# A change to a kernel

A Trainium2 kernel in raw Bass. Each change is traced through the code before it is run; then its result is given, and at the end why.

## The inputs

From the reference program:

~~~python
D_MODEL = 1024
BATCH = 1
SEQ = 256
DEPTH = 1
GRID_W = 64
CTX_LEN = 256
RET_HEADS = 8
RET_QK_DIM = 64
RET_V_DIM = 128
RET_QK_WIDTH = RET_HEADS * RET_QK_DIM
RET_V_WIDTH = RET_HEADS * RET_V_DIM
CHUNK = 128
ROPE_BASE = 10000.0
FOURIER_GROUPS = 4
FOURIER_GROUP_DIM = 128
FOURIER_WIDTH = FOURIER_GROUPS * FOURIER_GROUP_DIM
Q_OFF = 0
K_OFF = Q_OFF + RET_QK_WIDTH
V_OFF = K_OFF + RET_QK_WIDTH
G_OFF = V_OFF + RET_V_WIDTH
F_OFF = G_OFF + RET_V_WIDTH
IN_COLS = F_OFF + FOURIER_WIDTH
N_BRANCHES = 2
FFN_DIM = 2816
CONV_W = 3
N_MOD = 6
EPS = 1e-6
CHUNK_2 = 64
RMS_EPS = 1e-6
RW_HEADS = 8
RW_HEAD_DIM = 64
RW_WIDTH = RW_HEADS * RW_HEAD_DIM
RW_DECAY_LORA = 64
RW_AAA_LORA = 64
RW_GATE_LORA = 128
RW_GN_EPS = 64e-5
ML_HEADS = 4
ML_HEAD_DIM = 128
ML_WIDTH = ML_HEADS * ML_HEAD_DIM
ML_CONV = 4
ML_NORM_EPS = 1e-5
N_BRANCH = 2
PEER_HEADS = 8
PEER_KEYS = 128
PEER_EXPERTS = PEER_KEYS * PEER_KEYS
PEER_QDIM = 256
PEER_HALF = PEER_QDIM // 2
PEER_TOPK = 16
def setup_inputs(seed=0):
    out = dict(first_inputs(seed))
    for name, value in second_inputs(seed + 1).items():
        if name != "x":
            out[name + "_2"] = value
    return out
def setup_inputs(seed=0):
    import zlib
    import numpy as np
    out = dict(_drawn_inputs(seed))
    spreads = {}
    factors = {'b_mod': 2.731,
     'b_branch_gate': 36.556,
     'conv_b': 6.423,
     'norm1_g_2': 2.767,
     'rw_a0_2': 3.164,
     'rw_k_k_2': 64.0,
     'rw_k_a_2': 4.749,
     'rw_gn_w_2': 41.584,
     'rw_gn_b_2': 41.92,
     'ml_conv_q_b_2': 59.304,
     'ml_conv_k_b_2': 63.312,
     'ml_b_i_2': 64.0,
     'ml_norm_w_2': 39.84,
     'gate_b_2': 7.488,
     'norm2_g_2': 25.536,
     'final_g_2': 7.718}
    for name, (base, spread) in spreads.items():
        noise = np.random.default_rng([zlib.crc32(name.encode()), seed]).standard_normal(out[name].shape)
        drawn = base * np.exp(spread * noise) if base else spread * noise
        out[name] = __import__('jax').numpy.asarray(drawn.astype(out[name].dtype))
    for name, factor in factors.items():
        out[name] = (out[name] * factor).astype(out[name].dtype)
    return out
~~~

## The kernel

This version passes the check below. Parts that the changes do not touch are left out, as marked.

~~~python
from contextlib import ExitStack
import numpy as np
import concourse.bass as bass
from concourse import mybir
P = 128
D = 1024
KD = D // P
# ... lines 8 to 15 stand in the diff
ALU = mybir.AluOpType
ACT = mybir.ActivationFunctionType
AX = mybir.AxisListType.X
EXP_HALF = float(np.exp(-0.5))
PAGES = [("mod", 8), ("q", 2), ("k", 2), ("v", 4), ("g", 4), ("f", 2), ("bg", 8), ("ro", 4), ("fo", 2),
         ("wo", 4), ("up", 22), ("dn", 11), ("lora", 1), ("rkv", 6), ("mqk", 4), ("mv", 2), ("mo", 2),
         ("gt", 8), ("pm", 2), ("pr", 2), ("w2", 4), ("wq", 8), ("early", EARLY // 2), ("first", (EARLY - 2) // 2),
         ("peer", 129 - EARLY)]
PAGE = {}
NPAGES = 0
for _name, _n in PAGES:
    PAGE[_name] = NPAGES
    NPAGES += _n
# ... lines 29 to 31 left out
NWHOLE = PAGE["first"] - WHOLE0
def piece_no(p):
    return 2 * (p - SPLIT0) if p < WHOLE0 else 2 * (p - SPLIT0 - NWHOLE)
TURNS = [("q", 2), ("k", 4), ("v", 8), ("g", 4), ("f", 2), ("bg", 8), ("ro", 4), ("fo", 4), ("wo", 4), ("up", 22),
         ("dn", 4), ("lora", 1), ("rkv", 6), ("mqk", 4), ("mv", 2), ("mo", 2), ("if", 1), ("gt", 8), ("pm", 4),
         ("pr", 4), ("w2", 4), ("wq", 8), ("peer", 128)]
TURN = {}
_t = 0
for _name, _n in TURNS:
    TURN[_name] = _t
# ... lines 42 to 63 left out
PCONST = [("ident", 128), ("ones", 128), ("bones", 128), ("iota", 128)]
CP, NP_ = widths(PCONST)
SEMS = """acc_free0 acc_free1 x_in mod_used lo_ready fin_out out_dma c_silu stat1 mod2_step mod2_mm w_if_ready const1_in
 decay_exp decay_m ffn_ready gelu_done gated gated_hi x_new mqk_pad bon_in w_exp rk_ready const2_in gram_sb
 p1_mm mt_ready places place_no placed hi_ready g_mm selt_sb piece_used acc_ready hn_mm hn_sq hn_sqmm
# ... lines 69 to 72 left out
 key_mm selt_ready selt_mm oh_ready row_hot g_sb a_ready experts_done ach hn_cs hn_ln hn_root xfin c_in cols_in
 lg_ready root1 hraw h_hi wctx_arg wctx w_q part_hi decay_arg conv_mid conv_u mqk_conv lf_abs lf_ln mqk_taps
 m_arg m_exp zs_ready kk_root scan_done g_arg g_exp row_square fg_in fin_sq fin_root dch h_new part_in up_chain
 a_chain ret_ready mg_ready y_ready mod2_in0 mod2_in1""".split()
def build(nc, t, out):
    with ExitStack() as ctx:
        S = {n: ctx.enter_context(nc.semaphore(n)) for n in dict.fromkeys(SEMS)}
        loaded = [ctx.enter_context(nc.semaphore(f"page_loaded{i}")) for i in range(RING)]
        acc_free = [S["acc_free0"], S["acc_free1"]]
        B0 = 16512
        SPARE = (SCRATCH + 128 - B0) // 4
# ... lines 84 to 86 left out
        early = place("early", SPARE, [EARLY, L])
# ... lines 88 to 92 left out
        ring = place("ring", 38912, [RING, 2, 8, P])
        piece = place("piece", 45056, [2, 3, 8, P], F32R)
# ... lines 95 to 98 left out
        ps = ctx.enter_context(nc.psum_tensor("ps", [P, 8, 512], F32))
# ... lines 100 to 104 left out
        ident = pc[:, 0:128]
        ones = pc[:, 128:256]
        bones = pc[:, 256:384]
        iota = pc[:, 384:512]
        def c1(name, r=None, **kw):
            v = at(4096 + C1[name][0], C1[name][1])
            return v.rearrange(r, **kw) if r else v
        def c2(name, r=None, **kw):
            v = at(28672 + C2[name][0], C2[name][1])
            return v.rearrange(r, **kw) if r else v
        def w3(off, a, b=L):
            return arena[:, off:off + a * b].rearrange("p (a b) -> p a b", a=a)
        def pair(name, hi, lo, a):
# ... lines 118 to 124 stand in the diff
        mg_r = pair("mg", 22016, 25088, 8)
        ffn_r = pair("ffn", 0, 10752, 22)
        y_r = pair("y", 10752, 12800, 4)
        ym_r = pair("ym", 36864, 37888, 4)
        mg2_r = pair("mg2", 4096, 6144, 8)
        xctx = w3(0, 8)
        sq1 = at(8704, 4096).rearrange("p (k n) -> p k n", k=8)
        gates = w3(8704, 16)
        sg = w3(12800, 8)
        v_tok = w3(14848, 2, 1024)
        qraw = w3(16896, 8)
        qk = w3(18944, 8)
        kc_tok = w3(20992, 2, 512)
# ... lines 138 to 207 left out
        topi = at(12800, 512).rearrange("p (t g n) -> p t g n", t=2, g=16)
        topf = at(13312, 512).rearrange("p (t g n) -> p t g n", t=2, g=16)
        cand = at(13824, 448).rearrange("p (s t n) -> p s t n", s=2, t=2)
        best = at(17920, 256).rearrange("p (t g n) -> p t g n", t=2, g=8)
        posi = at(18176, 256).rearrange("p (t g n) -> p t g n", t=2, g=8)
        place_i = at(18432, 64).rearrange("p (c t n) -> p c t n", c=2, t=2).bitcast(U32)
        place_w = at(18624, 64).rearrange("p (c t n) -> p c t n", c=2, t=2)
        place_eq = [at(off, 1024).rearrange("p (a k j) -> p a k j", a=4, k=16) for off in (19456, 20480)]
        place_f = [at(off, 64).rearrange("p (c t n) -> p c t n", c=2, t=2) for off in (18496, 18560)]
        eqb = at(19456, 2048)
        selv = at(21504, 768).rearrange("p (t c n) -> p t c n", t=2, c=3)
        gsm = at(22272, 64)
        subk = at(28672, 2048).rearrange("p (g n) -> p g n", g=16)
# ... lines 221 to 227 stand in the diff
        gelu_t = at(0, 512, late).rearrange("p (b n) -> p b n", b=2)
        a_r = late_r[:, 768:1792].rearrange("p (c b n) -> p c b n", c=2, b=2)
        fin = at(0, 2048)
        mod = small[:, 0:96].rearrange("p (m c) -> p m c", c=2)
        csil = small[:, 96:112].rearrange("p (k c) -> p k c", c=2)
        gain = small[:, 112:128].rearrange("p (k c) -> p k c", c=2)
        lgpair = small[:, 128:136]
        lgrow = small[:, 136:152]
        wctx = small[:, 152:184].rearrange("p (t n) -> p t n", t=2)
        gain2 = small[:, 184:192]
        wend = small[:, 192:208].rearrange("p (j c) -> p j c", j=4)
        ucol = small[:, 208:216]
        ar2 = at(21024, 2048).rearrange("p (m a n) -> p m a n", m=8, a=2)
# ... lines 241 to 249 left out
        def _(sp):
            def page(p, i=0):
                sp.dma_start(ring[:, p % RING], t["stream"][p + RING * i]).then_inc(loaded[p % RING], 16)
# ... lines 253 to 257 left out
            for p in range(RING, SPLIT0 + RING):
                sp.wait_ge(S["mod_used"], p - RING + 1)
                page(p)
            def pages_split(p0, n, done):
                rounds = n // RING
                with sp.Fori(0, rounds) as i:
                    for u in range(RING):
                        sp.wait_ge(S["lo_ready"], 2 * RING * i + (done + 2 * u + 2))
                        page(p0 + u, i)
                for u in range(RING * rounds, n):
                    sp.wait_ge(S["lo_ready"], done + 2 * u + 2)
                    page(p0 + u)
            pages_split(SPLIT0 + RING, WHOLE0 - SPLIT0, 0)
            for n in range(NWHOLE):
                T = TURN["wq"] + n if n < 8 else TURN["peer"] + 2 * (n - 8) + 1
                sp.wait_ge(acc_free[T % 2], T // 2 + 1)
                page(WHOLE0 + RING + n)
            pages_split(PAGE["first"] + RING, NPAGES - PAGE["first"] - RING, 2 * (WHOLE0 - SPLIT0))
# ... lines 276 to 280 left out
        def _(pool):
# ... lines 282 to 296 left out
            def gated_page(u, i=0):
# ... lines 298 to 301 left out
                pool.wait_ge(acc_free[T % 2], T // 2 + 1 + LOOP // 2 * i)
                g.tensor_tensor(v, ga[:, b, :], v, ALU.mult).then_inc(S["gated"], 1)
                pool.wait_ge(S["gated_hi"], n + 1)
                hi, lo = (ffn_r[q][:, bass.ds(n, 1), :].rearrange("p a n -> p (a n)") for q in range(2))
                g.tensor_tensor(lo, v, hi.bitcast(F32), ALU.subtract).then_inc(S["ffn_ready"], 1)
            with pool.Fori(0, 3) as i:
# ... lines 308 to 326 left out
                    g.tensor_tensor(mt[:, 4 * gr:4 * gr + 4, :], gram[:, 4 * gr:4 * gr + 4, 0, :], m,
                                    ALU.mult).then_inc(S["mt_ready"], 1)
            def number(hh):
                pool.wait_ge(S["places"], hh + 1)
                e = place_eq[hh % 2]
                for c in range(2):
                    g.tensor_tensor(e[:, 2 * c:2 * c + 2], e[:, 2 * c:2 * c + 2],
                                    topf[:, :, 2 * hh + c, :].unsqueeze(2).to_broadcast([P, 2, 16, 16]),
                                    ALU.mult).then_inc(S["place_no"], 1)
                steps = 5 * hh + 2
                for m in (8, 4, 2):
                    pool.wait_ge(S["place_no"], steps)
                    g.tensor_tensor(e[:, :, :, 0:m], e[:, :, :, 0:m], e[:, :, :, m:2 * m], ALU.add).then_inc(S["place_no"], 1)
# ... lines 340 to 345 stand in the diff
                return piece_no(p)
            def three(o, a, b, start, stop, skip=False):
                m = mm(o, a[1], b[0], start=start, stop=False, skip_group_check=skip)
                mm(o, a[0], b[0], start=False, stop=False, skip_group_check=skip)
                mm(o, a[0], b[1], start=False, stop=stop, skip_group_check=skip)
                return m, mm_last[0]
            mm_last = [None]
            def mm(*args, **kw):
                mm_last[0] = nc.tensor.matmul(*args, **kw)
                return mm_last[0]
            def part(c, k):
                return piece[:, 0, c % 3, k, :], piece[:, 1, c % 3, k, :]
            def piece_in(c, i=0):
                pe.wait_ge(S["lo_ready"], c + 1 + 2 * LOOP * i)
            def turn(T, i=0):
                v = T // 2 + LOOP // 2 * i
                if not (isinstance(v, int) and v <= 0):
                    pe.wait_ge(acc_free[T % 2], v)
            def wide(p, T, rhs, ctx):
                turn(T)
                if ctx:
                    turn(T + 1)
                for s in range(2):
                    c = piece_of(p) + s
                    piece_in(c)
                    w = [piece[:, q, c % 3].rearrange("p k m -> p (k m)").rearrange("p (k m) -> p k m", k=4) for q in range(2)]
                    for b, lhs in enumerate((h, hctx_r)[:1 + ctx]):
                        for e in range(2):
                            half = slice(e * P, (e + 1) * P)
                            for kk in range(4):
# ... lines 376 to 380 left out
                                first, last = three(ps[:, (T + b) % 2, e * L:(e + 1) * L], a, m_, k == 0 and e == 0, k == 7,
                                                    True)
                                if b == 0 and e == 0 and kk == 0:
                                    first.then_inc(S["piece_used"], 1)
                        if s == 1:
                            last.then_inc(S["acc_ready"], 1)
# ... lines 387 to 389 left out
            def fm_piece(c, o, rhs, i=0, ready=None):
                piece_in(c, i)
                for k in range(8):
                    if ready:
                        tile_in(k, *ready)
                    first, last = three(o, part(c, k), (rhs[0][:, k, :], rhs[1][:, k, :]), k == 0, k == 7)
                    if k == 0:
                        first.then_inc(S["piece_used"], 1)
                return last
            def fm_page(p, T, rhs, i=0, ready=None):
                turn(T, i)
# ... lines 401 to 403 left out
                last.then_inc(S["acc_ready"], 1)
            def whole(p, s, o, ready=None):
                if s == 0:
                    pe.wait_ge(loaded[p % RING], 16 * (p // RING + 1))
                for k in range(8):
                    if ready:
                        tile_in(k, *ready)
                    m = mm(o, ring[:, p % RING, s, k, :], h_full[:, k, :], start=k == 0, stop=k == 7)
                return m
            def fm_pages(name, n, rhs, ready=None):
                rounds = n // LOOP if n >= 2 * LOOP else 0
                if rounds:
                    with pe.Fori(0, rounds) as i:
# ... lines 417 to 420 left out
            def packed(name, T, K, rhs, ready, tiles=8, units=None):
                for n in units or range(tiles * K):
# ... lines 423 to 425 left out
                    if tile % 2 == 0 and k == 0:
                        turn(T + tile // 2)
                    if ready and tile == 0:
                        tile_in(k, *ready)
                    first, last = three(ps[:, (T + tile // 2) % 2, (tile % 2) * L:(tile % 2 + 1) * L], part(c, n % 8),
                                        (rhs[0][:, k, :], rhs[1][:, k, :]), k == 0, k == K - 1)
                    if n % 8 == 0:
                        first.then_inc(S["piece_used"], 1)
                    if tile % 2 == 1 and k == K - 1:
                        last.then_inc(S["acc_ready"], 1)
# ... lines 436 to 457 left out
            for g in range(4):
                for q in range(2):
                    p = 2 * g + q
                    pe.wait_ge(loaded[p % RING], 16 * (p // RING + 1))
                    for k in range(4):
                        m = mm(ps[0:2, 4 + g, :], csil[:, 4 * q + k, :], ring[:, p % RING, k // 2, 4 * (k % 2):4 * (k % 2) + 4, :],
# ... lines 464 to 582 left out
            turn(T)
# ... lines 584 to 586 left out
            m.then_inc(S["acc_ready"], 1)
# ... lines 588 to 762 left out
            def key_scores(n):
                T = TURN["wq"] + n
                pe.wait_ge(acc_free[T % 2], T // 2 + 1)
                if n >= 2:
                    pe.wait_ge(S["key_sb"], n - 1)
                for e in range(4):
                    m = mm(ps[:, 6 + n % 2, e * P:(e + 1) * P], qP[:, 2 * n + e % 2, (e // 2) * P:(e // 2 + 1) * P],
                           subk[:, 2 * n + e % 2, :], start=True, stop=True)
                m.then_inc(S["key_mm"], 1)
            for n in range(8):
                T = TURN["wq"] + n
                turn(T)
                for s in range(2):
                    m = whole(PAGE["wq"] + n, s, ps[:, T % 2, s * L:(s + 1) * L], ("hraw", 32) if n + s == 0 else None)
                m.then_inc(S["acc_ready"], 1)
# ... lines 778 to 793 stand in the diff
                pe.wait_ge(S["selt_ready"], tt + 1)
                pe.wait_ge(S["placed"], 8)
# ... lines 796 to 822 stand in the diff
                fm_piece(c, ps[:, (T0 + e) % 2, 0:L], h, i).then_inc(S["acc_ready"], 1)
            def down(e, c, i=0):
                piece_in(c, i)
                pe.wait_ge(S["a_ready"], e + 1 + LOOP * i)
                for tt in range(2):
                    tok = slice(tt * P, (tt + 1) * P)
                    for half in range(2):
                        o = ps[:, 2 + 2 * tt + half, :]
                        a = a_r[:, 0, e % 2, tok], a_r[:, 1, e % 2, tok]
                        v = [piece[:, q, c % 3, 4 * half:4 * half + 4, :] for q in range(2)]
                        end = isinstance(i, int) and e == P - 1
                        f = mm(o, a[1], v[0], start=False, stop=False, skip_group_check=True)
                        if tt == 0 and half == 0:
                            f.then_inc(S["piece_used"], 1)
# ... lines 837 to 840 left out
            pe.wait_ge(S["g_sb"], L // 4)
            pe.wait_ge(S["h_new"], 24)
            for e in range(EARLY - 2):
                down(e, C0 + e)
            with pe.Fori(0, (P - EARLY) // LOOP) as i:
                for u in range(LOOP):
                    down(EARLY - 2 + u, C1 + 2 * u, i)
                    up(EARLY + u, C1 + 2 * u + 1, i)
            down(P - 2, C1 + 2 * (P - EARLY))
            down(P - 1, C1 + 2 * (P - EARLY) + 1)
        @block.scalar
        def _(act):
            A = nc.scalar.activation
            steps = [0]
            def ac(ins):
                steps[0] += 1
                ins.then_inc(S["ach"], 1)
                act.wait_ge(S["ach"], steps[0])
            def split(p, i=0):
                for s in range(2):
                    c = piece_no(p) + s
                    if s == 0:
                        act.wait_ge(loaded[p % RING], 16 * (p // RING + 1 + LOOP // RING * i))
                    if c >= 2 or not isinstance(i, int):
                        act.wait_ge(S["piece_used"], c - 1 + 2 * LOOP * i)
                    A(piece[:, 0, c % 3], ring[:, p % RING, s], ACT.Copy).then_inc(S["hi_ready"], 1)
            def stage(name, n, epilogue=None):
                rounds = n // LOOP if n >= 2 * LOOP else 0
                if rounds:
                    for u in range(LOOP):
                        split(PAGE[name] + u + 1)
                        epilogue(u, 0)
                    with act.Fori(1, rounds) as i:
                        for u in range(LOOP):
                            split(PAGE[name] + u + 1, i)
                            epilogue(u, i)
                for u in range(LOOP * rounds, n):
                    if PAGE[name] + u + 1 != WHOLE0:
                        split(PAGE[name] + u + 1)
                    if epilogue:
                        epilogue(u, 0)
            def evac(T, dst, func=ACT.Copy, src=slice(0, 512), i=0, per=0, **kw):
                act.wait_ge(S["acc_ready"], T + 1 + 2 * per * i)
                A(dst, ps[:, T % 2, src], func, **kw).then_inc(acc_free[T % 2], 1)
            def head_norm(src, sqb, pairs, base, banks, n, eps, between=None):
                for q in range(pairs):
                    act.wait_ge(S["hn_cs"], base + q + 1)
                    A(sqb[:, 2 * q:2 * q + 2, :], src[:, 2 * q:2 * q + 2, :], ACT.Square).then_inc(S["hn_sq"], 1)
# ... lines 889 to 891 left out
                for q in range(pairs):
                    act.wait_ge(S["hn_sqmm"], base + q + 1)
                    A(sqb[:, 2 * q:2 * q + 2, :], ps[:, banks[q], :].rearrange("p (a n) -> p a n", a=2), ACT.Ln,
                      scale=1.0 / n, bias=eps).then_inc(S["hn_ln"], 1)
                for q in range(pairs):
                    act.wait_ge(S["hn_ln"], base + q + 1)
                    A(sqb[:, 2 * q:2 * q + 2, :], sqb[:, 2 * q:2 * q + 2, :], ACT.Exp, scale=-0.5).then_inc(S["hn_root"], 1)
            def x_squares(u, name=None):
                if name:
                    T = TURN[name] + u
                    act.wait_ge(acc_free[T % 2], T // 2 + 1)
                else:
                    act.wait_ge(S["xfin"], 2 * u + 2)
                A(sq[:, 2 * u:2 * u + 2, :], xres[:, 2 * u:2 * u + 2, :], ACT.Square).then_inc(S["xs_sq"], 1)
            def x_norm(n):
                nc.scalar.preload_act_table_set("natural_log_exp_and_others")
                act.wait_ge(S["xs_mm"], n + 1)
                ac(A(rs, ps[:, 2, 0:L], ACT.Ln, scale=1.0 / D, bias=eps6))
                A(rs, rs, ACT.Exp, scale=-0.5).then_inc(S["xs_root"], 1)
# ... lines 911 to 916 left out
            A(sq1[:, :, 0:L], xres[:], ACT.Square).then_inc(S["sq1"], 1)
            A(sq1[:, :, L:], xctx, ACT.Square).then_inc(S["sq1"], 1)
# ... lines 919 to 923 left out
            ac(A(rs1, ps[:, 3, :], ACT.Ln, scale=1.0 / D, bias=eps6))
            A(rs1, rs1, ACT.Exp, scale=-0.5).then_inc(S["root1"], 1)
            split(SPLIT0)
            for n in range(16):
                c, k = n // 8, n % 8
                act.wait_ge(S["hraw"], n + 1)
                A((h, hctx_r)[c][0][:, k, :], (h_tmp, xctx)[c][:, k, :], ACT.Identity,
                  bias=mod[:, k, c:c + 1]).then_inc(S["h_hi"], 1)
# ... lines 932 to 940 left out
            for n in range(8):
                A(qdec[:, n, :], c1("pos_q")[:, (n // 4) * L:(n // 4 + 1) * L], ACT.Exp,
                  scale=lgpair[:, n:n + 1]).then_inc(S["w_q"], 1)
# ... lines 944 to 949 left out
            def sigmoids(name, dst, bias):
                def page(u, i=0):
                    T = TURN[name] + u
                    act.wait_ge(S["acc_ready"], T + 1)
                    for s in range(2):
                        m = 2 * u + s
                        a = A(dst[:, m, :], ps[:, T % 2, s * L:(s + 1) * L], ACT.Sigmoid, bias=col(bias, m))
                    a.then_inc(acc_free[T % 2], 1)
# ... lines 958 to 963 left out
            def bg_page(u):
                split(PAGE["bg"] + u + 1)
                bg_sigmoids(u)
            split(PAGE["bg"] + 1)
# ... lines 968 to 991 left out
            split(PAGE["ro"])
# ... lines 993 to 1002 left out
            for k in range(8):
                act.wait_ge(S["hraw"], 16 + k + 1)
                A(h[0][:, k, :], sq[:, k, :], ACT.Identity, bias=mod[:, 24 + k, 0:1]).then_inc(S["h_hi"], 1)
            def gated_part(u, i):
                act.wait_ge(S["gated"], LOOP * i + (u + 1))
                A(ffn_r[0][:, bass.ds(LOOP * i + u, 1), :].rearrange("p a n -> p (a n)"), uav[:, 2 * (u % 2) + 1, :],
                  ACT.Copy).then_inc(S["gated_hi"], 1)
            def conv_page(u, i):
                T, b = TURN["up"] + u, u % 2
                n = LOOP * i + u
                act.wait_ge(S["acc_ready"], T + 1 + LOOP * i)
                act.wait_ge(S["ffn_ready"], n + 1)
                c0 = COL["conv"][0]
                for s in range(2):
                    a = A(uav[:, 2 * b + s, :], ps[:, T % 2, s * L:(s + 1) * L], ACT.Identity,
                          scale=cols[:, bass.ds(8 * LOOP * i + (c0 + 8 * u + 4 * s + 1), 1)],
                          bias=cols[:, bass.ds(8 * LOOP * i + (c0 + 8 * u + 4 * s + 3), 1)])
                a.then_inc(S["conv_mid"], 1)
                if not (isinstance(i, int) and u == 0):
# ... lines 1022 to 1044 left out
            act.wait_ge(S["acc_ready"], T + 1)
            A(m_rows[0:4, 0, :], ps[0:4, T % 2, 0:L], ACT.Identity, bias=col("if_b", 0)[0:4])
            A(m_rows[0:4, 1, :], ps[32:36, T % 2, 0:L], ACT.Identity, bias=col("if_b", 1)[32:36]).then_inc(acc_free[T % 2], 1)
            gt_sigmoids = sigmoids("gt", gates2, "gate_b")
            def gate_page(u):
                split(PAGE["gt"] + u + 1)
# ... lines 1051 to 1054 left out
            for n in range(8):
                A(mqk[:, n, :], mqk_raw[:, n, 3:259], ACT.Identity, scale=cols[:, cq + 5 * n + 3:cq + 5 * n + 4],
                  bias=cols[:, cq + 5 * n + 4:cq + 5 * n + 5]).then_inc(S["mqk_conv"], 1)
            act.wait_ge(S["lf_abs"], 1)
            ac(A(m_rows[0:4, 2, :], m_rows[0:4, 2, :], ACT.Exp, scale=-1.0))
            A(m_rows[0:4, 2, :], m_rows[0:4, 2, :], ACT.Ln, bias=1.0).then_inc(S["lf_ln"], 1)
# ... lines 1061 to 1072 left out
            for n in range(4):
                act.wait_ge(S["m_arg"], n + 1)
                A(m_e[:, n % 2, :], m_e[:, n % 2, :], ACT.Exp, scale=-1.0).then_inc(S["m_exp"], 1)
# ... lines 1076 to 1081 left out
            for q in range(6):
                act.wait_ge(S["lora_mm"], q + 1)
                for e in range(2):
                    m = (2 * q + e) % 4
                    src = ps[:, 2 + q, e * L:(e + 1) * L]
                    if q < 2:
                        a = A(lw[:, m, :], src, ACT.Sigmoid, bias=col("w0", m))
                    elif q < 4:
                        a = A(aT[:, m, :], src, ACT.Sigmoid, bias=col("a0", m))
# ... lines 1091 to 1097 left out
            A(winv, cum, ACT.Exp, scale=-1.0).then_inc(S["w_exp"], 1)
            A(wprev, wprev, ACT.Exp).then_inc(S["w_exp"], 1)
            for q in range(2):
# ... lines 1101 to 1103 left out
                A(half, half, ACT.Exp, scale=-0.5).then_inc(S["kk_root"], 1)
# ... lines 1105 to 1126 left out
            head_norm(yT, rw_tmp, 2, 6, (4, 5), 64, eps_gn, lambda: split(PAGE["pm"] + 1))
            split(PAGE["pr"])
# ... lines 1129 to 1133 left out
            x_squares(3, "w2")
            x_norm(3)
            for k in range(8):
                act.wait_ge(S["hraw"], 32 + k + 1)
                A(h[0][:, k, :], h_full[:, k, :], ACT.Copy).then_inc(S["h_hi"], 1)
            def key_evac(n):
                act.wait_ge(S["key_mm"], n + 1)
                A(s_sb[:, :, 2 * n:2 * n + 2, :].rearrange("p t g n -> p t (g n)"),
                  ps[:, 6 + n % 2, :].rearrange("p (t n) -> p t n", t=2), ACT.Copy).then_inc(S["key_sb"], 1)
            for u in range(8):
                evac(TURN["wq"] + u, qP[:, 2 * u:2 * u + 2, :])
                if u >= 1:
                    key_evac(u - 1)
# ... lines 1147 to 1198 stand in the diff
            with act.Fori(0, (P - EARLY) // LOOP) as i:
                for u in range(LOOP):
                    split(PAGE["peer"] + 1 + u, i)
                    gelu(EARLY + u, i)
            act.wait_ge(S["a_ready"], P)
            act.dma_start(fgrow, t["fg"]).then_inc(S["fg_in"], 16)
            act.wait_ge(S["experts_done"], 1)
            for tt in range(2):
                A(at(1024 * tt, 1024).rearrange("p (a n) -> p a n", a=2), ps[:, 2 + 2 * tt:4 + 2 * tt, :], ACT.Square,
                  accum_out=fstat[:, tt:tt + 1]).then_inc(S["fin_sq"], 1)
            for tt in range(2):
                act.wait_ge(S["fin_sq"], tt + 1)
                A(fstat[:, 2 + tt:3 + tt], fstat[:, tt:tt + 1], ACT.Sqrt, scale=1.0 / D, bias=eps6).then_inc(S["fin_root"], 1)
        @block.vector
        def _(dve):
            V = nc.vector
            TT, STT, TS = V.tensor_tensor, V.scalar_tensor_tensor, V.tensor_scalar
            steps = [0]
            def dv(ins):
                steps[0] += 1
                ins.then_inc(S["dch"], 1)
                dve.wait_ge(S["dch"], steps[0])
            def split(p, i=0):
                for s in range(2):
                    c = piece_no(p) + s
                    dve.wait_ge(S["hi_ready"], c + 1 + 2 * LOOP * i)
                    TT(piece[:, 1, c % 3], ring[:, p % RING, s], piece[:, 0, c % 3].bitcast(F32),
                       ALU.subtract).then_inc(S["lo_ready"], 1)
            def stage(name, n, epilogue=None):
                rounds = n // LOOP if n >= 2 * LOOP else 0
                if rounds:
                    with dve.Fori(0, rounds) as i:
                        for u in range(LOOP):
                            split(PAGE[name] + u + 1, i)
                            if epilogue:
                                epilogue(u, i)
                for u in range(LOOP * rounds, n):
                    if PAGE[name] + u + 1 != WHOLE0:
                        split(PAGE[name] + u + 1)
# ... lines 1238 to 1248 left out
            def turn_read(T):
                dve.wait_ge(acc_free[T % 2], T // 2 + 1)
            def head_norm(src, sqb, pairs, base, banks, n, between=None, done=None):
# ... lines 1252 to 1258 left out
                for q in range(pairs):
# ... lines 1260 to 1262 left out
                    if done:
                        ins.then_inc(S[done], 1)
                if not done:
# ... lines 1266 to 1284 left out
            split(SPLIT0)
# ... lines 1286 to 1327 left out
            for q in range(4):
                if q == 3:
                    split(PAGE["bg"] + 1)
# ... lines 1331 to 1353 left out
            def bg_page(u):
                split(PAGE["bg"] + u + 1)
# ... lines 1356 to 1383 left out
            split(PAGE["ro"])
            lo_part(4, oT, o_r, "ret_ready")
            def merge_pages(names, pages, first_gate, gate, dst):
                def page_of(b, name):
                    def page(u_, i):
                        turns = 4 // pages[b]
                        for u in range(turns * u_, turns * (u_ + 1)):
                            T = TURN[name] + u
                            dve.wait_ge(S["acc_ready"], T + 1)
# ... lines 1393 to 1395 left out
                            if b == 0:
                                TT(d2, v, g2, ALU.mult).then_inc(acc_free[T % 2], 1)
                            else:
                                TT(g2, v, g2, ALU.mult).then_inc(acc_free[T % 2], 1)
                                dve.wait_ge(acc_free[T % 2], T // 2 + 1)
# ... lines 1401 to 1407 left out
            def residual(name, gate=None):
                def add(u, i=0):
                    T = TURN[name] + u
                    dve.wait_ge(S["acc_ready"], T + 1)
# ... lines 1412 to 1419 left out
                    ins.then_inc(acc_free[T % 2], 1)
# ... lines 1421 to 1425 left out
                dve.wait_ge(acc_free[T % 2], T // 2 + 1)
                dve.wait_ge(acc_free[(T - 1) % 2], (T - 1) // 2 + 1)
# ... lines 1428 to 1431 left out
            def conv_page(u, i):
# ... lines 1433 to 1436 left out
                for s in range(2):
                    x, y = ps[:, T % 2, s * L:(s + 1) * L], uav[:, 2 * b + s, :]
                    STT(y[:, 1:], x[:, :L - 1], cols[:, bass.ds(8 * LOOP * i + (c0 + 4 * s), 1)], y[:, 1:], ALU.mult,
                        ALU.add).then_inc(S["up_chain"], 1)
                    dve.wait_ge(S["up_chain"], 2 * n + (s + 1))
                    ins = STT(y[:, :L - 1], x[:, 1:], cols[:, bass.ds(8 * LOOP * i + (c0 + 4 * s + 2), 1)], y[:, :L - 1],
                              ALU.mult, ALU.add)
                    ins.then_inc(S["conv_u"] if s == 0 else acc_free[T % 2], 1)
# ... lines 1445 to 1469 left out
            def gate_page(u):
                split(PAGE["gt"] + u + 1)
# ... lines 1472 to 1617 left out
            def pm_between():
                split(PAGE["pm"] + 1)
# ... lines 1620 to 1628 left out
            split(PAGE["pr"])
# ... lines 1630 to 1634 left out
            x_norm(3, h_full, col("norm2_g", 0, 8))
            def dn(ins):
                steps[0] += 1
                ins.then_inc(S["dch"], 1)
                return steps[0]
            def after(step):
                dve.wait_ge(S["dch"], step)
            def first(v, x):
# ... lines 1643 to 1679 left out
            def equal(hh):
# ... lines 1681 to 1683 left out
                TT(place_eq[hh % 2], iota[:, 0:16].unsqueeze(1).unsqueeze(1).to_broadcast([P, 4, 16, 16]),
                   place_f[hh % 2].rearrange("p c t n -> p (c t) n").unsqueeze(3).to_broadcast([P, 4, 16, 16]),
                   ALU.is_equal).then_inc(S["places"], 1)
            def gather(hh):
                dve.wait_ge(S["place_no"], 5 * hh + 5)
                e = place_eq[hh % 2].rearrange("p (c t) k j -> p c t k j", c=2)
                TT(selv[:, :, 0:2, 16 * hh:16 * hh + 16].rearrange("p t c k -> p c t k"), e[:, :, :, :, 0], e[:, :, :, :, 1],
                   ALU.add).then_inc(S["placed"], 1)
            def rows_of(hh):
                both = [(tt, 2 * hh + c) for tt in range(2) for c in range(2)]
                return [[a[:, tt, g_, :] for tt, g_ in both] for a in (s_sb, topv, topi)]
            def head_first(hh, n):
                if hh < 8:
                    if n == 0:
                        dve.wait_ge(S["key_sb"], hh + 1)
                        heads[hh] = []
                    srcs, vals, _ = rows_of(hh)
                    heads[hh].append(first(vals[n], srcs[n]))
            def select(hh):
                srcs, vals, idxs = rows_of(hh)
# ... lines 1704 to 1711 stand in the diff
                pairs = dn(TT(cd[:, :, 64:112].rearrange("p t (a b) -> p t a b", a=12),
                              u[:, :, 4:16].unsqueeze(3).to_broadcast([P, 2, 12, 4]),
                              v[:, :, 0:4].unsqueeze(2).to_broadcast([P, 2, 12, 4]), ALU.add))
                after(pairs)
                srcs = [cd[:, tt] for tt in range(2)]
                vals, idxs = ([a[:, tt, hh, :] for tt in range(2)] for a in (best, posi))
# ... lines 1718 to 1723 stand in the diff
                           ALU.subtract).then_inc(S["g_arg"], 1)
                shifts(hh)
                head_first(hh + 1, 0)
                rank(hh)
                head_first(hh + 1, 1)
                widen(hh)
                head_first(hh + 1, 2)
                start(hh)
                head_first(hh + 1, 3)
                column(hh)
                equal(hh)
            def gates_of(tt):
                return selv[:, tt, 2, :].rearrange("p (h k) -> p h k", h=8)
# ... lines 1737 to 1748 left out
            after(last)
            last = dn(TT(e[:, :, :, 0:8], e[:, :, :, 0:8], e[:, :, :, 8:16], ALU.add))
            after(sums)
            sums = dn(V.reciprocal(gsm[:, 0:16], gsm[:, 0:16]))
            after(last)
            last = dn(TT(e[:, :, :, 0:4], e[:, :, :, 0:4], e[:, :, :, 4:8], ALU.add))
            after(sums)
            for tt in range(2):
                gv = gates_of(tt)
                TT(gv, gv, gsm[:, 8 * tt:8 * tt + 8].unsqueeze(2).to_broadcast([P, 8, 16]), ALU.mult).then_inc(S["selt_ready"], 1)
            after(last)
            last = dn(TT(e[:, :, :, 0:2], e[:, :, :, 0:2], e[:, :, :, 2:4], ALU.add))
            after(last)
# ... lines 1762 to 1768 stand in the diff
                        dve.wait_ge(S["g_mm"], 8 * i + (b - 3))
                    if b % 4 == 0:
                        TT(row_hot[b // 2], iota.unsqueeze(1).to_broadcast([P, 4, P]),
                           selT[:, 0, bass.ds(16 * i + 2 * b, 4)].unsqueeze(2).to_broadcast([P, 4, P]), ALU.is_equal)
                    for e in range(2):
                        ins = TS(col_hot[b % 4][e], iota, selT[:, 1, bass.ds(16 * i + (2 * b + e), 1)],
                                 selT[:, 2, bass.ds(16 * i + (2 * b + e), 1)], ALU.is_equal, ALU.mult)
                    ins.then_inc(S["oh_ready"], 1)
            dve.wait_ge(S["selt_sb"], 2)
# ... lines 1778 to 1783 stand in the diff
                b = e % 2
                dve.wait_ge(acc_free[T % 2], T // 2 + 1 + LOOP // 2 * i)
                a_t = gelu_t[:, b, :]
                TT(a_t, ready, G[:, :, bass.ds(LOOP * i + e, 1)].rearrange("p n a -> p (n a)"),
                   ALU.mult).then_inc(S["a_chain"], 1)
                dve.wait_ge(S["a_chain"], 2 * e + 1 + 2 * LOOP * i)
                V.tensor_copy(a_r[:, 0, b, :], a_t).then_inc(S["a_chain"], 1)
                dve.wait_ge(S["a_chain"], 2 * e + 2 + 2 * LOOP * i)
                TT(a_r[:, 1, b, :], a_t, a_r[:, 0, b, :].bitcast(F32), ALU.subtract).then_inc(S["a_ready"], 1)
            def early_gate(e):
                if e >= 2:
                    dve.wait_ge(S["piece_used"], piece_no(PAGE["first"]) + e)
                gate(e, 0, early[:, e, :])
            early_gate(0)
            early_gate(1)
            for e in range(2, EARLY, 2):
                split(PAGE["first"] + e // 2)
                early_gate(e)
                early_gate(e + 1)
            with dve.Fori(0, (P - EARLY) // LOOP) as i:
                for u in range(LOOP):
                    split(PAGE["peer"] + 1 + u, i)
                    gate(EARLY + u, i, gelu_t[:, (EARLY + u) % 2, :])
# ... lines 1807 to 1813 left out
def lay_out(x):
# ... lines 1815 to 1842 left out
    blocks = list(u[:EARLY]) + list(v[:EARLY - 2])
    for e in range(EARLY, P):
# ... lines 1845 to 1885 left out
    scale = 1.0 / np.sqrt(P * L)
# ... lines 1887 to 1891 left out
    k1 = {"cosq": cos / 8, "sinq": sin / 8, "cosk": cos, "sink": sin, "dist_f": np.maximum(dist, 0),
          "dist_b": np.maximum(-dist, 0), "mask12": 1 + (dist == 0),
          "dft_d": np.concatenate([np.cos(dn), np.sin(dn)], axis=1) * scale, "dft_l": dft_l,
# ... lines 1895 to 1904 left out
    kp = {"ident": np.eye(P), "ones": np.ones((P, P)), "bones": same, "iota": np.broadcast_to(q[None], (P, P))}
    def pack(vals, table):
        return np.concatenate([np.asarray(vals[n], np.float32).reshape(P, -1) for n, _ in table], axis=1)
    both = np.stack([f["x"][0], f["ctx"][0]])
# ... lines 1909 to 1915 left out
def kernel(**inputs):
# ... lines 1917 to 1919 left out
    nc = _bacc.Bacc("TRN2", target_bir_lowering=False, num_devices=1, dynamic_dma_scratch_size=SCRATCH)
# ... lines 1921 to 1929 left out
~~~

## The check

Each version is built for the chip and then run in the instruction-level simulator with its race detector on. The run must end, and the outputs must be finite and agree with the reference within bounds. A version can fail by a data race, a semaphore race, a deadlock, NaN or inf, wrong values, a read of memory that it has not written, or a refusal by the build. The simulator fills memory that was never written with NaN and refuses most reads of bytes that still belong to an earlier tile. The race detector takes semaphore waits and drains, with what follows from them, as order. Queue order serves between TensorE's matmuls and transposes, except in the row-tile case below; on another engine it does not order a compute instruction's write after an earlier compute instruction's read, whatever the distance. It also counts as data races, when nothing orders them, two engines on one PSUM bank and 32-partition quadrant, reads included; two matmuls from different row tiles of one tiling mode into one bank and quadrant; and two Pool instructions in which different Q7 cores both read or both write the same 16 partitions, the cores being counted from each operand's start partition. A wait on an engine's compute instruction covers its earlier compute instructions. Most reads of SBUF or PSUM bytes last written under another tensor's name are refused, padding included.

## Change 1, to the kernel above

~~~diff
--- before.py
+++ after.py
@@ -8,8 +8,9 @@
 L = 256
 RING = 3
 LOOP = 6
-EARLY = 8
-SCRATCH = 4096
+EARLY = 14
+CHOICE = 10
+SCRATCH = 1024
 F32 = mybir.dt.float32
 F32R = mybir.dt.float32r
 U32 = mybir.dt.uint32
@@ -118,7 +119,7 @@
             return place(name + "_hi", hi, [a, L], F32R), place(name + "_lo", lo, [a, L], F32R)
         h = h_r[:, 0], h_r[:, 1]
         h_tmp = w3(12800, 8)
-        h_full = w3(0, 8)
+        h_full = w3(30720, 8)
         hctx_r = pair("hctx", 2048, 25088, 8)
         o_r = pair("o", 29184, 18944, 8)
         z_r = pair("z", 17920, 20992, 4)
@@ -221,7 +222,7 @@
         G = arena[:, 0:32768].rearrange("p (n e) -> p n e", e=128)
         selT = at(0, 768, late).rearrange("p (c n) -> p c n", c=3)
         row_hot = [v.rearrange("p (n e) -> p n e", n=4) for v in (at(768, 512, late), at(1280, 512, late), row_more, small)]
-        gate_banks = (6, 7, 0, 1)
+        gate_banks = (6, 7, 0)
         col_hot = [v.rearrange("p (n e) -> p n e", n=2) for v in (at(1792, 256, late), cols[:, 0:256],
                                                                   pc[:, 0:256])]
         col_hot = [[v[:, 0], v[:, 1]] for v in col_hot] + [[cols[:, 256:384], pc[:, 256:384]]]
@@ -340,6 +341,13 @@
                     steps += 1
             for hh in range(7):
                 number(hh)
+            first = PAGE["first"]
+            for s in range(2):
+                c = piece_no(first) + s
+                if s == 0:
+                    pool.wait_ge(loaded[first % RING], 16 * (first // RING + 1))
+                pool.wait_ge(S["piece_used"], c - 1 - s)
+                g.tensor_copy(piece[:, 0, c % 3], ring[:, first % RING, s]).then_inc(S["hi_ready"], 1)
         @block.tensor
         def _(pe):
             def piece_of(p):
@@ -778,16 +786,16 @@
                 if n >= 1:
                     key_scores(n - 1)
             key_scores(7)
-            def early_up(e):
-                T = TURN["peer"] + e
-                turn(T)
-                whole(PAGE["early"] + e // 2, e % 2, ps[:, T % 2, 0:L]).then_inc(S["acc_ready"], 1)
             for n in range(4):
                 for k in range(4):
                     m = mm(ps[:, 2 + n, k * P:(k + 1) * P], xres[:, 4 * (n % 2) + k, (n // 2) * P:(n // 2 + 1) * P], ident,
                            start=k == 0, stop=False, skip_group_check=True)
             m.then_inc(S["x_in_psum"], 1)
-            for e in range(EARLY - 1):
+            def early_up(e):
+                T = TURN["peer"] + e
+                turn(T)
+                whole(PAGE["early"] + e // 2, e % 2, ps[:, T % 2, 0:L]).then_inc(S["acc_ready"], 1)
+            for e in range(CHOICE - 1):
                 early_up(e)
             pe.wait_ge(S["key_sb"], 8)
             for tt in range(2):
@@ -796,27 +804,39 @@
                 for c in range(3):
                     m = nc.tensor.transpose(ps[:, 6 + tt, c * P:(c + 1) * P], selv[:, tt, c, :], ident)
                 m.then_inc(S["selt_mm"], 1)
-            early_up(EARLY - 1)
-            def scatter(i):
-                for b in range(8):
-                    n = 4 * i + b // 2
-                    pe.wait_ge(S["oh_ready"], 2 * n + (b % 2 + 1))
-                    if b % 2 == 0:
-                        if b % 4 == 2:
-                            pe.wait_ge(S["row_hot"], 2 * i + (b // 4 + 1))
-                        if not isinstance(i, int):
-                            pe.wait_ge(S["g_sb"], 4 * i + (b // 2 - 3))
+            early_up(CHOICE - 1)
+            def scatter(q):
+                for b in range(2):
+                    pe.wait_ge(S["oh_ready"], 2 * q + b + 1)
+                    if b == 0:
+                        if q % 2 == 1:
+                            pe.wait_ge(S["row_hot"], q // 2 + 1)
+                        if q >= 3:
+                            pe.wait_ge(S["g_sb"], q - 2)
                     for e in range(2):
-                        c = 2 * (b % 2) + e
-                        m = mm(ps[:, gate_banks[b // 2], c * P:(c + 1) * P], row_hot[b // 2][:, c, :], col_hot[b % 4][e],
-                               start=True, stop=True)
+                        c = 2 * b + e
+                        m = mm(ps[:, gate_banks[q % 3], c * P:(c + 1) * P], row_hot[q % 4][:, c, :],
+                               col_hot[2 * (q % 2) + b][e], start=True, stop=True)
                     m.then_inc(S["g_mm"], 1)
+            def early_step(n):
+                e, k = CHOICE + n // 8, n % 8
+                T, p = TURN["peer"] + e, PAGE["early"] + e // 2
+                if k == 0:
+                    turn(T)
+                    turn(T + 1)
+                    pe.wait_ge(loaded[p % RING], 16 * (p // RING + 1))
+                m = mm(ps[:, 1, (T % 2) * L:(T % 2 + 1) * L], ring[:, p % RING, e % 2, k, :], h_full[:, k, :], start=k == 0,
+                       stop=k == 7)
+                if k == 7:
+                    m.then_inc(S["acc_ready"], 1)
             pe.wait_ge(S["selt_sb"], 2)
-            turn(TURN["peer"] + EARLY)
-            turn(TURN["peer"] + EARLY + 1)
-            scatter(0)
-            with pe.Fori(1, L // 16) as i:
-                scatter(i)
+            turn(TURN["peer"] + CHOICE)
+            turn(TURN["peer"] + CHOICE + 1)
+            for q in range(L // 4):
+                scatter(q)
+                n, k = (q - 3) // 14, (q - 3) % 14
+                if 0 <= n < EARLY - CHOICE and k < 8:
+                    early_step(8 * n + k)
             C0, C1, T0 = piece_of(PAGE["first"]), piece_of(PAGE["peer"]), TURN["peer"]
             def up(e, c, i=0):
                 turn(T0 + e, i)
@@ -1147,52 +1167,56 @@
             key_evac(7)
             def early_gelu(e):
                 evac(TURN["peer"] + e, early[:, e, :], ACT.Gelu, slice(0, L))
-            for e in range(5):
+            for e in range(CHOICE - 2):
                 early_gelu(e)
-            split(PAGE["first"])
             for tt in range(2):
                 act.wait_ge(S["g_arg"], tt + 1)
                 A(selv[:, tt, 2, :], selv[:, tt, 2, :], ACT.Exp).then_inc(S["g_exp"], 1)
-            for e in range(5, EARLY - 1):
-                early_gelu(e)
+            early_gelu(CHOICE - 2)
             act.wait_ge(S["x_in_psum"], 1)
             for tt in range(2):
                 act.wait_ge(S["selt_mm"], tt + 1)
                 A(selT[:, :, tt * P:(tt + 1) * P], ps[:, 6 + tt, 0:384].rearrange("p (a n) -> p a n", a=3),
                   ACT.Copy).then_inc(S["selt_sb"], 1)
-            early_gelu(EARLY - 1)
-            def gates_out(i, b):
-                act.wait_ge(S["g_mm"], 8 * i + (2 * b + 2))
-                A(G[:, bass.ds(16 * i + 4 * b, 4), :], ps[:, gate_banks[b % 4], :].rearrange("p (a n) -> p a n", a=4),
+            early_gelu(CHOICE - 1)
+            def gates_out(q):
+                act.wait_ge(S["g_mm"], 2 * q + 2)
+                A(G[:, 4 * q:4 * q + 4, :], ps[:, gate_banks[q % 3], :].rearrange("p (a n) -> p a n", a=4),
                   ACT.Copy).then_inc(S["g_sb"], 1)
-            def rows(i):
-                for b in range(4):
-                    r, done = row_hot[b], 2 * i + (b // 2 + 1)
-                    if b % 2 == 1:
-                        if not isinstance(i, int):
-                            act.wait_ge(S["g_mm"], 8 * i + (2 * b - 6))
-                        for e in range(4):
-                            a = A(r[:, e, :], iota, ACT.Square, scale=-1.0,
-                                  bias=selT[:, 0, bass.ds(16 * i + (4 * b + e), 1)])
-                        a.then_inc(S["row_square"], 1)
-                    if b % 2 == 0 and not isinstance(i, int) or b >= 2:
-                        gates_out(i, b - 2)
-                    if b % 2 == 1:
-                        act.wait_ge(S["row_square"], done)
-                        A(r, r, ACT.Relu, scale=-1.0, bias=1.0).then_inc(S["row_hot"], 1)
-                        if b == 1 and not isinstance(i, int):
-                            gates_out(i, b - 2)
+            def rows(q):
+                r = row_hot[q % 4]
+                if q >= 4:
+                    act.wait_ge(S["g_mm"], 2 * q - 6)
+                for e in range(4):
+                    a = A(r[:, e, :], iota, ACT.Square, scale=-1.0, bias=selT[:, 0, 4 * q + e:4 * q + e + 1])
+                a.then_inc(S["row_square"], 1)
+            def rows_end(q):
+                act.wait_ge(S["row_square"], q // 2 + 1)
+                A(row_hot[q % 4], row_hot[q % 4], ACT.Relu, scale=-1.0, bias=1.0).then_inc(S["row_hot"], 1)
             act.wait_ge(S["selt_sb"], 2)
-            rows(0)
-            with act.Fori(1, L // 16) as i:
-                rows(i)
-            gates_out(L // 16 - 1, 2)
-            gates_out(L // 16 - 1, 3)
+            late_e = CHOICE
+            for q in range(L // 4):
+                if q % 2 == 1:
+                    rows(q)
+                if q >= 2 and q % 4 != 1:
+                    gates_out(q - 2)
+                if q % 2 == 1:
+                    rows_end(q)
+                if q >= 2 and q % 4 == 1:
+                    gates_out(q - 2)
+                if late_e < EARLY and q == 13 + 14 * (late_e - CHOICE):
+                    T = TURN["peer"] + late_e
+                    act.wait_ge(S["acc_ready"], T + 1)
+                    A(early[:, late_e, :], ps[:, 1, (T % 2) * L:(T % 2 + 1) * L], ACT.Gelu).then_inc(acc_free[T % 2], 1)
+                    late_e += 1
+            gates_out(L // 4 - 2)
+            gates_out(L // 4 - 1)
             def gelu(e, i=0):
                 T = TURN["peer"] + e
                 act.wait_ge(S["acc_ready"], T + 1 + LOOP * i)
                 act.wait_ge(S["a_ready"], LOOP * i + (e - 1))
                 A(gelu_t[:, e % 2, :], ps[:, T % 2, 0:L], ACT.Gelu).then_inc(acc_free[T % 2], 1)
+            act.wait_ge(S["hi_ready"], piece_no(PAGE["first"]) + 2)
             for u in range(1, (EARLY - 2) // 2):
                 split(PAGE["first"] + u)
             split(PAGE["peer"])
@@ -1704,8 +1728,6 @@
                 first_places(srcs, vals, idxs, heads[hh])
                 ready = seconds(srcs, vals, taken(srcs, vals))
                 second_places(srcs, vals, idxs, ready)
-                if hh:
-                    gather(hh - 1)
                 cd, u, v = cand[:, hh % 2], topv[:, :, 2 * hh, :], topv[:, :, 2 * hh + 1, :]
                 TT(cd[:, :, 0:64].rearrange("p t (a b) -> p t a b", a=4), u[:, :, 0:4].unsqueeze(3).to_broadcast([P, 2, 4, 16]),
                    v.unsqueeze(2).to_broadcast([P, 2, 4, 16]), ALU.add)
@@ -1718,6 +1740,8 @@
                 first_places(srcs, vals, idxs, [first(v, x) for v, x in zip(vals, srcs)])
                 ready = seconds(srcs, vals, taken(srcs, vals))
                 found[hh] = second_places(srcs, vals, idxs, ready)
+                if hh:
+                    gather(hh - 1)
                 if hh == 7:
                     for tt in range(2):
                         TT(gates_of(tt), best[:, tt], best[:, tt, :, 0:1].to_broadcast([P, 8, 16]),
@@ -1762,7 +1786,6 @@
             e = e.rearrange("p (c t) k j -> p c t k j", c=2)
             TT(selv[:, :, 0:2, 112:128].rearrange("p t c k -> p c t k"), e[:, :, :, :, 0], e[:, :, :, :, 1],
                ALU.add).then_inc(S["placed"], 1)
-            split(PAGE["first"])
             def onehots(i):
                 for b in range(8):
                     if not (isinstance(i, int) and b < 4):
@@ -1778,6 +1801,7 @@
             onehots(0)
             with dve.Fori(1, L // 16) as i:
                 onehots(i)
+            split(PAGE["first"])
             dve.wait_ge(S["g_sb"], L // 4)
             def gate(e, i, ready):
                 T = TURN["peer"] + e
~~~

### Trace

1. The diff in order.
 - Constants: EARLY 8→14, CHOICE 10 new, SCRATCH 4096→1024; `early` becomes [14, L].
 - `h_full` moves from arena word 0 to 30720. `gate_banks` drops bank 1.
 - Pool gains two copies into `piece` hi slots for page `first`, incrementing `hi_ready`.
 - PE: `early_up` runs to expert 9, `scatter` is unrolled over q=0..63, and `early_step` computes experts 10..13 in bank 1.
 - ACT: `split(first)` is removed, `rows`/`gates_out` are unrolled, late Gelus are added, and so is a wait on `hi_ready`.
 - DVE: `gather(hh-1)` moves later, and `split(first)` moves after the onehots.

2. Space. B0=16512 bytes. Before: SCRATCH+128=4224, plus 8·1024=8192, ends at 12416, leaving 4096 bytes below B0. After: 1152+14336=15488, leaving 1024 bytes. `early` itself ends below the arena. Whether `row_more` (512 words) or another tensor sits between them stands in left-out placement lines, so the printed lines show no overlap.

3. Page counts. `early` has 7 pages, `first` 6, `peer` 115. `lay_out` gives 14+12=26 blocks, 13 pages. The steady loop has 114/6=19 trips, an integer, using `peer`+1..`peer`+114; the last `first` pass of DVE, e=12, splits `first`+6 = `peer`. ACT splits `first`+1..5 and then `peer`. The counts agree. NWHOLE=15.

4. Ring. Page `first` is WHOLE0+15 = WHOLE0+3+12, so SP loads it after `acc_free` for peer+9. It replaces early page 4 (experts 8, 9), which is right. `first`+1 waits for peer+11 and `first`+2 for peer+13, replacing early pages 5 and 6. Early page 5 is loaded after peer+5. `first`+3 waits for `lo_ready` C+2, where C=piece_no(first); DVE reaches that after waiting for Pool's hi copies, so both readers of the slot are covered.

5. Can the Pool copy overwrite a piece still in use? Its wait is `c - 1 - s`, so C-1 for both halves. For s=1 the slot was chunk C-2's, and `piece_used` at C-1 proves only the first matmul of C-2. That wait alone is insufficient. However, Pool is past `number(6)`, which waited for `places` 7. DVE's `head_first` waits for `key_sb`, ACT's `key_evac` for `key_mm`, and PE issues that matmul after all w2 pieces. A wait on an engine's compute instruction covers its earlier compute instructions, so C-2 and C-1 are finished. The chain closes it.

6. Can `hi_ready` be met by the wrong engine? ACT's earlier increments end at C before its `key_evac`, which Pool follows through the same chain. ACT's next split follows `act.wait_ge(S["hi_ready"], piece_no(PAGE["first"]) + 2)`. DVE waits for C+1 and C+2, which only Pool can supply. No two increments compete. The copy is SBUF to SBUF, allowed on Pool; Pool already writes F32R in `ffn_r`.

7. Can selection lock up? ACT does Gelus 0..7, waits for `g_arg`, then Exp, Gelu 8, selT, Gelu 9. PE does ups 0..8, where up 8 needs Gelu 6, then the transposes, then up 9, which needs Gelu 7. `selt_ready` needs the Exp, which comes after Gelu 7 only. Pool's `loaded` wait needs Gelu 9, but Pool owes DVE nothing after `number(6)` in the printed lines. No cycle.

8. Moved `gather`. `equal(hh)` rewrites `place_eq[hh%2]`, last read by `gather(hh-2)` inside `select(hh-1)`. The gather of hh-1 still precedes `equal(hh)` and reads the other buffer. Its `place_no` wait, 5·(hh-1)+5, is unchanged.

9. Scatter. At q=0 PE waits for `oh_ready` 1, 2; q=1 for 3, 4 and `row_hot` 1; q=3 for `g_sb` 1, so bank 6 was read by `gates_out(0)`. At q=63: `oh_ready` 127, 128, `row_hot` 32, `g_sb` 61; bank 6 (`gate_banks` index 63%3=0) was last read by `gates_out(60)`. DVE's b maps to 2·(q%4)+b, so `col_hot` index 2·(q%2)+b matches b%4. DVE's reuse wait 8i+b-3 is exactly the matmul of four groups earlier.

10. ACT rows. q=5 waits for `g_mm` 4, which ends q=1's reads of `row_hot[1]`. q=63 waits for 120, ending q=59. `row_square` q//2+1 is 1 at q=1 and 32 at q=63. At q=5, `rows_end(5)` precedes `gates_out(3)`, and `gates_out(2)` came at q=4; hence the order 0,1,2,… holds. PE at q=5 needs `g_sb` 3, given by ACT at q=4. No cycle.

11. Bank 1. `TURN["peer"]`=110, even. Before scatter, PE waits for turns of 10 and 11, hence Gelus 8 and 9, so banks 0 and 1 are free. Steps run at q=3..10, 17..24, 31..38, 45..52; ACT reads at q=13, 27, 41, 55. Does PE write one half while ACT reads the other? At k=0 for expert 11, `turn(T + 1)` requires expert 10's release, and likewise for 12 and 13. PE at q=17 waits for ACT's read at q=13, which needs only matmuls through q=10 plus `gates_out(11)`, that is PE q=11. No cycle. By the Trainium skill's PSUM page, `start` clears the whole bank's bits; the other half is finished, and no scatter uses bank 1 between the eight steps.

12. Hand-over to `up`. Expert 14 uses bank 0, last read by a gates copy. `pe.wait_ge(S["g_sb"], L // 4)` stands before the loop. Expert 15 waits for 13's release. Banks 2..5 are untouched.

13. `h_full` at words 30720..32767 is G for q=60..63. The last early step is at q=52; `gates_out(60)` waits for `g_mm` 122, later on PE, so the overwrite is ordered. `subk` ends at 30720. Earlier tenants there (`o_r` hi to 31232, part of c2's area) belong to finished phases as printed; full ranges are left out.

14. Tail. `early_gate(e)` waits for `piece_used` C+e, the first matmul of down(e-1), so down(e-2) is done with `a_r`. DVE's `split(first)` before its `g_sb` wait feeds down(0) and down(1). `gelu_t` and `a_r` overwrite selT and row_hot only after `g_sb` 64.

15. Weighing. No printed step leads to a failure. The riskiest new access is Pool's copy into the slot of chunk C-2, closed by `places`, `key_sb` and `key_mm`. The remaining doubt is tensors in the shrunken 1024 bytes and the unseen users of word 30720. The forecast is a pass.

Verdict before the run: it passes the check (chance of passing: 77 in 100).

### Result

The version passed the check.

## Why change 1 passed

A near version failed with a data race:

~~~text
PsumBankConflict: PSUM bank conflict (core 0): PE WRITE(ps) and the earlier Activation READ(ps) both use PSUM bank 1, partitions 0-31, and nothing orders them: the earlier instruction is Activation instruction #683 and engine PE is only synchronized with Activation instructions through #681.
Prior Instruction I-9150 : ACT Activation wait:S[acc_ready]>=121 out=[dt.float32@early_50_set+2560:[[3584, 128], [1, 256]]] in=[dt.float32@ps_set+512:[[4096, 128], [1, 256]], 0, 1, 0] func=ActivationFunctionType.Gelu  update:S[acc_free0]++1
[cut]
~~~

From that version to this one:

~~~diff
--- before.py
+++ after.py
@@ -824,4 +824,5 @@
                 if k == 0:
                     turn(T)
+                    turn(T + 1)
                     pe.wait_ge(loaded[p % RING], 16 * (p // RING + 1))
                 m = mm(ps[:, 1, (T % 2) * L:(T % 2 + 1) * L], ring[:, p % RING, e % 2, k, :], h_full[:, k, :], start=k == 0,
@@ -832,10 +833,9 @@
             turn(TURN["peer"] + CHOICE)
             turn(TURN["peer"] + CHOICE + 1)
-            steps = 0
             for q in range(L // 4):
                 scatter(q)
-                if 3 <= q and steps < 8 * (EARLY - CHOICE) and steps <= (q - 3) * 8 * (EARLY - CHOICE) // 56:
-                    early_step(steps)
-                    steps += 1
+                n, k = (q - 3) // 14, (q - 3) % 14
+                if 0 <= n < EARLY - CHOICE and k < 8:
+                    early_step(8 * n + k)
             C0, C1, T0 = piece_of(PAGE["first"]), piece_of(PAGE["peer"]), TURN["peer"]
             def up(e, c, i=0):
@@ -1205,5 +1205,5 @@
                 if q >= 2 and q % 4 == 1:
                     gates_out(q - 2)
-                if late_e < EARLY and q == 6 + 14 * (late_e - CHOICE + 1):
+                if late_e < EARLY and q == 13 + 14 * (late_e - CHOICE):
                     T = TURN["peer"] + late_e
                     act.wait_ge(S["acc_ready"], T + 1)
~~~

The tightest place is bank 1 during the scatter. Experts 10 to 13 all accumulate there, the even ones in the lower half, the odd ones in the upper, while ACT reads finished halves. The PSUM page and the message count conflicts by bank and quadrant, so separate halves do not help.

For expert 11, T=121. `turn(T)` waits for `acc_free1` at 60, which is expert 9's release. `turn(T + 1)` waits for `acc_free0` at 61, which is expert 10's Gelu. The near version lacked that second wait. Its message shows that Gelu: `acc_ready` at 121, `early` offset 2560 = 10·256, bank 1. The PE write is cut, but it must be one of expert 11's steps: expert 10's own steps come before that Gelu through `acc_ready`, expert 12's `turn(T)` waits for that Gelu, and the scatter does not use bank 1.

The near schedule put expert 10's last step at q=16, expert 11's first at q=17 and ACT's Gelu at q=20. Adding only the wait would make PE stop at q=17 while ACT first needed `gates_out(18)`, so a deadlock (not run). The present schedule ends expert 10 at q=10, reads it at q=13 after `gates_out(11)`, and resumes at q=17. The same gap recurs at 24, 27, 31 and at 38, 41, 45.

The trace in hindsight. The forecast was right. Step 11 decided it: it asked about PE writing one half while ACT reads the other, closed it with `turn(T + 1)`, and checked that the wait makes no cycle. One sentence of step 7 is false as written: Pool does owe DVE something after `number(6)`, since DVE's `split(PAGE["first"])` waits for the `hi_ready` counts that only Pool supplies, as step 6 says. That wait stands after the onehots, outside the selection, so step 7's conclusion of no cycle holds. Step 15 ranked Pool's copy as the riskiest access, although the near failure lay at step 11's place. Steps 2 and 13 left placement and earlier tenants to left-out lines; step 5's order of the w2 pieces before `key_mm` also rests partly on them. The pass settles these doubts for the checker, not for the chip.

To carry over. When several accumulations share one PSUM bank in separate halves and another engine reads finished halves between them, check that each new group's first matmul waits for the other engine's read of the other half, and that this read's place in its own queue needs no later matmul.
